# A change to a kernel

A Trainium2 kernel in raw Bass. Each change is traced through the code before it is run; then its result is given, and at the end why.

## The inputs

From the reference program:

~~~python
D_MODEL = 1024
BATCH = 1
SEQ = 512
DEPTH = 1
N_BRANCH = 4
MIX = D_MODEL // 4
ML_HEADS = 4
ML_DH = MIX // ML_HEADS
ML_CHUNK = 64
GLA_HEADS = 4
GLA_DH = MIX // GLA_HEADS
GLA_RANK = 16
GLA_TAU = 16.0
GLA_CHUNK = 16
CONF_WIDTH = 31
SC_WIDTH = 3
FFN_WIDTH = 3
FFN_HIDDEN = ((8 * D_MODEL // 3 + 255) // 256) * 256
EPS = 1e-6
IN_SPLITS = (
    ("ml_q", MIX), ("ml_k", MIX), ("ml_v", MIX), ("ml_o", MIX),
    ("ml_i", ML_HEADS), ("ml_f", ML_HEADS),
    ("gla_q", MIX), ("gla_k", MIX), ("gla_v", MIX), ("gla_r", MIX), ("gla_a", GLA_RANK),
    ("conf", 2 * MIX),
    ("sc", 3 * MIX),
    ("gate", N_BRANCH * D_MODEL),
)
IN_WIDTH = sum(w for _, w in IN_SPLITS)
POOL_WIDTH = D_MODEL // 2
POOL_GROUPS = 4
POOL_GROUP_DIM = POOL_WIDTH // POOL_GROUPS
POOL_WINDOWS = (2, 4, 8, 16)
N_HEADS = 8
HEAD_DIM = 64
ATTN_WIDTH = N_HEADS * HEAD_DIM
ROT_DIM = HEAD_DIM // 4
ROPE_THETA = 500000.0
IDX_HEADS = 8
IDX_DIM = 64
TOPK_MAX = 256
Q_BLOCK = 128
def setup_inputs(seed=0):
    out = dict(first_inputs(seed))
    for name, value in second_inputs(seed + 1).items():
        if name != "x":
            out[name + "_2"] = value
    return out
def setup_inputs(seed=0):
    import zlib
    import numpy as np
    out = dict(_drawn_inputs(seed))
    spreads = {}
    factors = {'tm_post_g': 3.066,
     'cm_post_g': 3.112,
     'ml_i_bias': 64.0,
     'ml_norm_g': 7.443,
     'gla_a_bias': 6.866,
     'gla_norm_g': 6.089,
     'conf_dw_b': 8.0,
     'conf_ln_g': 6.412,
     'conf_ln_b': 34.152,
     'conf_out_b': 25.09,
     'merge_gate_b': 8.0,
     'conv_b_2': 4.422,
     'norm_mix_g_2': 2.955,
     'norm_ffn_g_2': 3.384}
    for name, (base, spread) in spreads.items():
        noise = np.random.default_rng([zlib.crc32(name.encode()), seed]).standard_normal(out[name].shape)
        drawn = base * np.exp(spread * noise) if base else spread * noise
        out[name] = __import__('jax').numpy.asarray(drawn.astype(out[name].dtype))
    for name, factor in factors.items():
        out[name] = (out[name] * factor).astype(out[name].dtype)
    return out
~~~

## The kernel

This version passes the check below. Parts that the changes do not touch are left out, as marked.

~~~python
import numpy as np
import concourse.bass as bass
from concourse import mybir
from contextlib import ExitStack
FP32 = mybir.dt.float32
F32R = mybir.dt.float32r
U32 = mybir.dt.uint32
ALU = mybir.AluOpType
ACT = mybir.ActivationFunctionType
AX = mybir.AxisListType
P = 128
D = 1024
S = 512
KT = D // P
# ... lines 15 to 17 left out
HD = 64
# ... lines 19 to 28 left out
TOPK = S // 4
# ... lines 30 to 98 left out
        self.bank, self.n, self.full = bank, n, None
class Tiles:
# ... lines 101 to 113 left out
    def number(self, full):
        n = [0] * 8
        for t, times in self.order:
            if t.full is None:
# ... lines 118 to 120 left out
GATE_OF = {"y3": "gate3", "y2": "gate2", "y0": "gate0", "y1": "gate1", "yp": "gp", "ya": "ga"}
ORDER = {0: tuple(range(8)), 1: tuple(range(8)), 2: (7, 0, 1, 2, 3, 4, 5, 6), 3: tuple(range(8))}
def program(nc, A, out):
    ctx = ExitStack()
    with ctx:
# ... lines 126 to 128 left out
        def sem(name):
            if name not in sems:
                sems[name] = ctx.enter_context(nc.semaphore(name))
            return sems[name]
# ... lines 133 to 145 left out
        rstd = sb("rstd", [P, S])
# ... lines 147 to 152 left out
        bank = [ctx.enter_context(nc.psum_tensor(f"bank{b}", [P, 512], FP32)) for b in range(8)]
# ... lines 154 to 171 left out
        gates, merged = area(0, KT, S), area(KT * S, KT, S)
# ... lines 173 to 231 left out
        def wait_full(eng, t, i=0):
            s, n, step = t.full
            eng.wait_ge(s, n + i * step)
        def wait_read(eng, t, i=0):
            eng.wait_ge(read[t.bank], t.n + i)
# ... lines 237 to 241 left out
        def release(ins, t):
            ins.then_inc(read[t.bank], 1)
# ... lines 244 to 252 left out
        U, unit = {}, 0
        for name, n in [("sc", 3), ("conf", 2), ("ifa", 1), ("ml", 4), ("gate3", 4), ("y3", 1), ("gla", 4),
                        ("gate2", 4), ("y2", 1), ("gate0", 4), ("y0", 1), ("gate1", 4), ("y1", 1),
                        ("wo", 4), ("up1", FT), ("down1", FT // 2),
                        ("pool", 2), ("q", 2), ("k", 2), ("v", 2), ("iq", 2), ("ikw", 1), ("gp", 4), ("yp", 2),
                        ("ga", 4), ("ya", 2), ("wo2", 4), ("up2", FT), ("down2", FT // 2)]:
# ... lines 259 to 271 left out
        def ga_step(n):
            return n // 2 if n < 16 and n % 2 else None
        READ_FIRST = (7, 0, 1, 2, 3, 4, 5, 6)
        tiles, T = Tiles(), {}
# ... lines 276 to 328 left out
        for name, n in (("q", 2), ("k", 4), ("v", 4), ("iq", 4), ("ikw", 1)):
# ... lines 330 to 334 left out
        for name in ("gp", "yp"):
            take(name, GEMM, 8)
        take("ga", GEMM[:3], 8)
        take("o", HOLD + GEMM[3:], TT)
        for n in range(HEADS + 4):
# ... lines 340 to 343 left out
            if out_step(n) is not None:
                take("oT", AUX)
        take("ya", GEMM, 8)
        take("wo2", GEMM, 8)
        take("ss5", HOLD)
        take("up2", GEMM, 4, FT // 2)
        take_all("down2")
        take("fin", tuple(range(8)), 2 * TT)
        for name, per, step in [(n, 2, 1) for n in ("sc", "conf", "ml", "gla", "gate0", "gate1", "gate2", "gate3", "wo", "pool", "q", "k",
                                                    "v", "iq", "gp", "ga", "wo2")] + \
                [("up1", 2, 2), ("up2", 2, 2), ("ifa", 1, 1), ("ikw", 1, 1), ("yp", 4, 1), ("ya", 4, 1)] + \
# ... lines 355 to 369 left out
        def _(sp):
# ... lines 371 to 433 left out
            cols(U["ikw"], w2, KT, C_IK, IKW)
            column_units("gp", w2, C_GATE2)
            column_units("yp", A["w_pool_proj_2"][0], 0, 2, 4)
            column_units("ga", w2, C_GATE2 + D)
            column_units("ya", A["w_attn_proj_2"][0], 0, 2, 4)
            column_units("wo2", A["w_out_2"][0], 0)
# ... lines 440 to 445 left out
        def _(pool):
# ... lines 447 to 449 left out
            pool.dma_start(gl_low[:, S:S + MIX], A["gla_w_a2"][0]).then_inc(sem("bias_in"), 16)
            pool.memset(eps, EPS).then_inc(sem("eps_set"), 1)
            pool.memset(one, 1.0).then_inc(sem("eps_set"), 1)
            wait_full(pool, T["xT"][KT - 1])
            pool.memset(sc_z[:, :, 0:2], 0.0).then_inc(sem("pads"), 1)
            wait_full(pool, T["ada0"][0])
            pool.memset(cf_u[:, :, 0:30], 0.0).then_inc(sem("pads"), 1)
            def lo(u):
                pool.wait_ge(hi_done, u + 1)
                pool.tensor_tensor(w_lo[u % 2][:, :], raw[u % 2][:, :], w_hi[u % 2][:, :].bitcast(FP32), ALU.subtract)\
                    .then_inc(parted[u % 2], 1)
            for u in range(U["gate2"] + 1):
                lo(u)
            for k in range(2):
                wait_read(pool, T["gla"][4 + k])
            wait_read(pool, T["ml_qk"][MH * TT - 1])
            wait_read(pool, T["ml_qk"][MH * TT - 2])
            for n in range(MT * TT):
                t, j = divmod(n, TT)
                if n:
                    wait_full(pool, T["gl_u"][n - 1])
                for hh in range(2):
                    h = 2 * t + hh
                    pool.tensor_tensor(tbuf[:, hh, :].rearrange("p (c d) -> p c d", c=CPT),
                                       gl_v[:, j, h * HD:(h + 1) * HD].unsqueeze(1).broadcast_to([P, CPT, HD]),
                                       const("chunk_of").unsqueeze(2).broadcast_to([P, CPT, HD]), ALU.mult)\
                        .then_inc(sem("gl_placed"), 1)
            for u in range(U["y2"], U["up1"] + 1):
                lo(u)
            def hidden(n, conv_done):
                pool.nop().then_inc(sem("hid" + n), 1)
                with pool.Fori(0, FT // 2) as i:
                    for k in range(2):
                        pool.wait_ge(sem("silu" + n), i * 2 + k + 1)
                        conv_done(k, 1, i)
                        pool.tensor_tensor(work[:, bass.ds(i * (2 * S) + k * S, S)], cbuf[:, k, 0, :], cbuf[:, k, 1, :],
                                           ALU.mult).then_inc(sem("hid" + n), 1)
            def conv1_done(k, part, i):
                wait_read(pool, T["up1"][2 * k + part], i)
            def conv2_done(k, part, i):
                pool.wait_ge(sem("conv2"), i * 4 + (2 * k + part + 1))
            hidden("1", conv1_done)
            pool.wait_ge(sem("ss4_sum"), 1)
            pool.dma_start(pool_w[:, :, :], A["pool_w_2"][0].rearrange("g c d -> c g d")).then_inc(sem("pool_w_in"), 16)
            pool.dma_start(cst[:, N_CONST - 2 * S:N_CONST], A["consts"][:, N_CONST:]).then_inc(sem("rope_in"), 16)
            pool.memset(pool_t[:, 0, 0:16], 0.0).then_inc(sem("pads"), 1)
            lo(U["q"])
            pool.wait_ge(sem("rope_in"), 16)
            wait_read(pool, T["ss4"][0])
            for name in ("rope_cos", "rope_sin"):
                pool.tensor_tensor(const(name), const(name), rstd[:, :], ALU.mult).then_inc(sem("rope_scaled"), 1)
            pool.wait_ge(sem("rope_scaled"), 2)
            for n in range(13):
                if n < 8 and n % 2 == 0:
                    lo(U["q"] + n // 2 + 1)
                if n == 8:
                    lo(U["v"] + 1)
                    lo(U["v"] + 2)
                if n >= 8 and n % 2 == 0:
# ... lines 509 to 515 stand in the diff
            hidden("2", conv2_done)
        @block.scalar
        def _(act):
            ch = Chain(act, "act_step")
            vector_load(act, 0)
            def split(u, i=0, units=0):
                act.wait_ge(loaded[u % 2], loaded_at(u) + (i * 16 if units else 0))
                if u >= 2:
                    act.wait_ge(w_used, u - 1 + i)
                act.activation(w_hi[u % 2][:, :], raw[u % 2][:, :], ACT.Copy).then_inc(hi_done, 1)
            sqn = [0]
            def square(src):
                n = sqn[0]
                if n >= 2:
                    act.wait_ge(sem("sq_used"), n - 1)
                sqn[0] += 1
                return act.activation(sq[:, n % 2, :], src, ACT.Square)
            def squares(k):
                for c in range(KT):
                    act.wait_ge(sem("x_ready"), KT * k + c + 1)
                    c = ORDER[k][c]
                    square(x[:, c, :]).then_inc(sem("sq_ready"), 1)
            def log_and_exp():
                act.preload_act_table_set("natural_log_exp_and_others")
            def rsqrt(t):
                wait_full(act, t)
                ch.link(act.activation(rstd[:, :], bank[t.bank][:, :], ACT.Ln, bias=eps))
                act.activation(rstd[:, :], rstd[:, :], ACT.Exp, scale=-0.5).then_inc(read[t.bank], 1)
            hn = [0]
            def norm_hi(shift=None):
                for c in range(KT):
                    hn[0] += 1
                    act.wait_ge(sem("h_t"), hn[0])
                    b = 0.0 if shift is None else mod[:, shift + c:shift + c + 1]
                    act.activation(h_hi[:, c, :], tbuf[:, c % 2, :], ACT.Identity, bias=b).then_inc(sem("h_hi"), 1)
            def y_split(src, k, n):
                act.wait_ge(sem("y_src"), n)
                act.activation(y_hi[:, k, :], src, ACT.Copy).then_inc(sem("y_hi"), 1)
            def out_of(t, dst, func, **kw):
                wait_full(act, t)
                src = bank[t.bank][:, :]
                if len(dst.shape) == 3:
                    src = src[:, 0:dst.shape[1] * dst.shape[2]].rearrange("p (a b) -> p a b", a=dst.shape[1])
                release(act.activation(dst, src, func, **kw), t)
            def gate_step(name, c, bias, u, used):
                split(u + 1)
                for k in range(2):
                    cc = 2 * c + k
                    if used is not None:
                        wait_read(act, T[used][cc])
                    out_of(T[name][cc], gates[:, cc, :], ACT.Sigmoid, **({} if bias is None else {"bias": col("merge_gate_b", bias + cc)}))
            wait_read(act, T["vec"][0])
            act.activation(c_act, col("c", 0, KT), ACT.Silu).then_inc(sem("c_act"), 1)
            log_and_exp()
            for c in range(KT):
                wait_full(act, T["xT"][c])
                act.activation(x[:, c, :], bank[T["xT"][c].bank][:, :], ACT.Copy).then_inc(sem("x_ready"), 1)
                act.wait_ge(sem("x_ready"), c + 1)
                act.nop().then_inc(read[T["xT"][c].bank], 1)
# ... lines 575 to 600 left out
            release(act.activation(ml_rows[0:MH, 2, :], ml_rows[0:MH, 2, :], ACT.Ln, bias=1.0), t)
            u = U["ml"]
            for k, (dst, func, scale) in enumerate(((ml_q, ACT.Copy, HEAD_SCALE), (ml_k, ACT.Copy, 1.0), (None, None, None),
                                                    (ml_o, ACT.Sigmoid, 1.0))):
                split(u + k + 1)
                if dst is not None:
# ... lines 607 to 612 left out
            def raw_gate(name, cc, bias=None):
                out_of(T[name][cc], gates[:, cc, :], ACT.Identity, **({} if bias is None else {"bias": col("merge_gate_b", bias + cc)}))
            def open_gates(name):
                for cc in range(KT):
                    wait_read(act, T[name][cc])
                    act.activation(gates[:, cc, :], gates[:, cc, :], ACT.Sigmoid).then_inc(sem(f"{name}_open"), 1)
            act.wait_ge(sem("ml_cols"), 1)
            act.activation(ml_mt, ml_mt, ACT.Exp, scale=-1.0).then_inc(sem("ml_floor"), 1)
            for n in range(MH * TT):
                h, j = divmod(n, TT)
                N = S - j * P
# ... lines 624 to 628 left out
                release(act.activation(tbuf[:, n % 2, 0:N], bank[T["ml_d"][n].bank][:, 0:N], ACT.Exp,
# ... lines 630 to 632 left out
                if n - 2 in GATE3_AFTER:
                    raw_gate("gate3", GATE3_AFTER[n - 2], 3 * KT)
# ... lines 635 to 643 left out
            for cc in (6, 7):
                raw_gate("gate3", cc, 3 * KT)
            open_gates("gate3")
# ... lines 647 to 680 left out
            def gate2(tiles):
                for cc in tiles:
                    if cc % 2 == 0:
                        split(U["gate2"] + cc // 2 + 1)
                    wait_read(act, T["y3"][cc])
                    raw_gate("gate2", cc, 2 * KT)
            def gla_squares(c):
# ... lines 688 to 693 left out
                release(act.activation(gl_sq, bank[t.bank][:, :], ACT.Square), t)
# ... lines 695 to 699 left out
            open_gates("gate2")
# ... lines 701 to 722 left out
                    act.wait_ge(sem("added"), KT * n + c + 1)
# ... lines 724 to 790 left out
            for n, c in enumerate(READ_FIRST):
                t = T["down1"][c]
                wait_full(act, t)
                ins = summed_square(1, n, bank[t.bank][:, :])
                ins.then_inc(sem("y_sq"), 1)
                if n == 0:
                    release(act.activation(ybuf[:, c, :], bank[t.bank][:, :], ACT.Copy), t)
            rsqrt(T["ss3"][0])
            for c in range(KT):
                act.wait_ge(sem("x_ready"), 2 * KT + c + 1)
                act.activation(h_hi[:, c, :], x[:, c, :], ACT.Identity, scale=col("norm_mix_g_2", c)).then_inc(sem("h_hi"), 1)
                if c == 0:
                    split(U["pool"] + 1)
                act.activation(ybuf[:, c, :], x[:, c, :], ACT.Square).then_inc(sem("x_sq"), 1)
            split(U["q"])
            rsqrt(T["ss4"][0])
            t = T["rstd_tok"][0]
            wait_full(act, t)
            ch.link(act.activation(rstd_tok, bank[t.bank][:, 0:TT], ACT.Ln, bias=eps))
            release(act.activation(rstd_tok, rstd_tok, ACT.Exp, scale=-0.5), t)
            split(U["q"] + 1)
            rn = [0]
            def rotary():
                n = rn[0]
                if n >= 2:
                    act.wait_ge(sem("roped"), n - 1)
                rn[0] += 1
                return n % 2
            for name, scale in (("q", HEAD_SCALE), ("k", 1.0)):
                for c in range(4):
                    if (name, c) == ("q", 2):
                        for g in range(POOL_G):
                            t = T["pl"][g]
                            wait_full(act, t)
                            act.activation(y_hi[:, g, :], bank[t.bank][:, :], ACT.Identity, scale=col("pool_scale_2", g)).then_inc(sem("y_hi"), 1)
                    if c % 2 == 0 and (name, c) != ("q", 0):
                        split(U[name] + c // 2 + 1)
                    k = rotary()
                    out_of(T[name][c], tbuf[:, k, :], ACT.Copy, scale=scale)
            for c in range(2):
                split(U["v"] + c + 1)
            for c in range(4):
                if c % 2 == 0:
                    split(U["iq"] + c // 2 + 1)
                k = rotary()
                out_of(T["iq"][c], tbuf[:, k, :], ACT.Copy)
            split(U["ikw"] + 1)
            t = T["ikw"][0]
            wait_full(act, t)
            k = rotary()
            act.activation(gl_low[0:NH2, 0:S], bank[t.bank][HD:HD + NH2, :], ACT.Copy, scale=float(NH2) ** -0.5)
            act.activation(tbuf[0:HD, k, :], bank[t.bank][0:HD, :], ACT.Copy)
            release(act.activation(tbuf[HD:P, k, :], bank[t.bank][0:HD, :], ACT.Copy), t)
            def indexer(qt):
                N = (qt + 1) * P
                for h in range(NH2):
                    n = (qt - 1) * NH2 + h
                    t = T["idx"][n]
                    wait_full(act, t)
                    if n >= 2:
                        act.wait_ge(sem("idx_used"), n - 1)
                    else:
# ... lines 853 to 873 stand in the diff
                act.activation(at_s[:, n % 2, 0:N], at_s[:, n % 2, 0:N], ACT.Exp, bias=at_m[:, n % 16:n % 16 + 1],
                               accum_out=at_sum[:, n % 16:n % 16 + 1]).then_inc(sem("at_exp"), 1)
            def at_turned(n):
                N, t = (n // NH2 + 1) * P, T["pt"][n]
                wait_full(act, t)
                if n >= 2:
                    act.wait_ge(sem("at_pv"), n - 1)
                release(act.activation(at_pt[:, n % 2, 0:N], bank[t.bank][:, 0:N], ACT.Copy), t)
            for n in range(HEADS + 4):
                if n < HEADS:
# ... lines 884 to 889 stand in the diff
                    qt = out_step(n)
                    t = T["oT"][qt]
                    wait_full(act, t)
# ... lines 893 to 899 stand in the diff
            for c in range(4):
                split(U["wo2"] + c + 1)
                for n in (2 * c, 2 * c + 1):
                    act.wait_ge(sem("x_ready"), 3 * KT + n + 1)
                    if n < KT - 1:
                        summed_square(2, n, x[:, n, :]).then_inc(sem("x5_sq"), 1)
            act.wait_ge(w_used, U["up2"])
            for c in range(KT):
                act.activation(h_hi[:, c, :], x[:, c, :], ACT.Identity, scale=col("norm_ffn_g_2", c)).then_inc(sem("h_hi"), 1)
                if c == 3:
                    summed_square(2, KT - 1, x[:, KT - 1, :]).then_inc(sem("x5_sq"), 1)
            rsqrt(T["ss5"][0])
            ffn("2", ("conv_w_2/0", "conv_w_2/1", "conv_w_2/2"), "conv_b_2")
            log_and_exp()
            for n in range(2 * TT):
                t = T["fin"][n]
                wait_full(act, t)
                act.activation(h_hi[:, n, :], bank[t.bank][:, :], ACT.Square, accum_out=fin_s[:, n:n + 1]).then_inc(sem("fin_sq"), 1)
            act.wait_ge(sem("fin_sum"), 1)
            r = fin_s[:, 2 * TT:3 * TT]
            ch.link(act.activation(r, r, ACT.Ln, scale=1.0 / D, bias=eps))
            act.activation(r, r, ACT.Exp, scale=-0.5).then_inc(sem("fin_rstd"), 1)
        @block.tensor
        def _(pe):
            def weights_ready(u, i=0):
                pe.wait_ge(parted[u % 2], u // 2 + 1 + i)
            def three(dst, u, at, n, hi, lo, first, last):
                s = u % 2
                pe.matmul(dst, w_hi[s][:, at:at + n], hi, start=first, stop=False)
                pe.matmul(dst, w_hi[s][:, at:at + n], lo, start=False, stop=False)
                return pe.matmul(dst, w_lo[s][:, at:at + n], hi, start=False, stop=last)
            def three_v(dst, u, at, n, hi, lo, first, last):
                s = u % 2
                pe.matmul(dst, hi, w_hi[s][:, at:at + n], start=first, stop=False)
                pe.matmul(dst, lo, w_hi[s][:, at:at + n], start=False, stop=False)
                return pe.matmul(dst, hi, w_lo[s][:, at:at + n], start=False, stop=last)
            def ada_columns(t, n, first):
                if n == first:
                    wait_free(pe, t)
                alone = n in ADA_BY_PE
                if alone:
                    pe.wait_ge(sem(f"ada_in{n}"), 16)
                    pe.wait_ge(sem("c_act"), 1)
                else:
                    pe.wait_ge(sem("ada_summed"), summed(n))
                for k in range(2):
                    at = 2 * (n - first) + k
                    for r in range(KT if alone else 1):
                        mm = pe.matmul(bank[t.bank][:, at:at + 1], ada_place(n)[:, r, k * P:(k + 1) * P],
                                       c_act[:, r:r + 1] if alone else one, start=r == 0, stop=r == KT - 1 or not alone)
                mm.then_inc(sem("ada_turned"), 1)
            hseen = [0]
            def column_unit(u, tl, kt=KT, hi=h_hi, lo=h_lo, j=0, rows=P, fresh=False, at=0):
                weights_ready(u, j)
                C = UNIT // kt
                for n, t in enumerate(tl):
                    wait_free(pe, t, j)
                    for k in range(kt):
                        if fresh and n == 0:
                            pe.wait_ge(sem("h_ready"), hseen[0] + k + 1)
                        mm = three(bank[t.bank][0:rows, :], u, k * C + (at + n) * P, rows, hi[:, k, :], lo[:, k, :], k == 0, k == kt - 1)
# ... lines 961 to 1030 left out
            def ml_scores(h, j):
                n = h * TT + j
                t, N, lo = T["ml_d"][n], S - j * P, (h % 2) * HD
# ... lines 1034 to 1038 left out
                done(pe.matmul(bank[t.bank][:, 0:N], ml_k[lo:lo + HD, h // 2, j * P:(j + 1) * P], ml_q[lo:lo + HD, h // 2, j * P:S],
# ... lines 1040 to 1063 left out
            for cc in (6, 7):
                column_tile("gate3", cc)
# ... lines 1066 to 1161 left out
            def ffn(n):
# ... lines 1163 to 1165 left out
                else:
                    column_unit(up, T["up2"][0:1], fresh=True)
# ... lines 1168 to 1170 left out
                    column_unit(up, T["up2"][1:2], at=1)
# ... lines 1172 to 1255 left out
            column_unit(U["ikw"], T["ikw"], rows=P)
            wait_read(pe, T["ikw"][0])
            swap()
            turn(T["iwT"][0], [(qt * NH2, gl_low[0:NH2, qt * P:(qt + 1) * P]) for qt in range(TT)])
            def indexer(qt):
                pe.wait_ge(sem("roped"), 13)
                for h in range(NH2):
                    t, lo = T["idx"][(qt - 1) * NH2 + h], (h % 2) * HD
                    wait_free(pe, t)
                    done(pe.matmul(bank[t.bank][:, 0:(qt + 1) * P], iq[lo:lo + HD, h // 2, qt * P:(qt + 1) * P],
                                   ik[lo:lo + HD, 0:(qt + 1) * P], start=True, stop=True), t)
# ... lines 1267 to 1273 left out
            gate_two("gp", 0, 2)
            indexer(2)
            gate_two("gp", 2, 4)
            indexer(3)
            pe.wait_ge(sem("y_lo"), 8 + POOL_G)
            proj_units("yp")
            def scores(n):
                qt, h = divmod(n, NH2)
                lo = (h % 2) * HD
                t = T["s"][n]
                wait_free(pe, t)
                done(pe.matmul(bank[t.bank][:, 0:(qt + 1) * P], at_q[lo:lo + HD, h // 2, qt * P:(qt + 1) * P],
                               at_k[lo:lo + HD, h // 2, 0:(qt + 1) * P], start=True, stop=True), t)
# ... lines 1287 to 1300 left out
            for n in range(HEADS + 4):
# ... lines 1302 to 1307 left out
                if ga_step(n) is not None:
                    column_tile("ga", ga_step(n))
                if out_step(n) is not None:
# ... lines 1311 to 1314 left out
            proj_units("ya")
            for c in range(4):
                column_unit(U["wo2"] + c, T["wo2"][2 * c:2 * c + 2], fresh=c == 0)
# ... lines 1318 to 1323 left out
        def _(dve):
            ch = Chain(dve, "dve_step")
            def lo(u, i=0):
                dve.wait_ge(hi_done, u + 1 + i)
                dve.tensor_tensor(w_lo[u % 2][:, :], raw[u % 2][:, :], w_hi[u % 2][:, :].bitcast(FP32), ALU.subtract)\
                   .then_inc(parted[u % 2], 1)
            hn = [0]
            def norm_lo(ss, gains, shift=None):
                wait_read(dve, T[ss][0])
                for c in range(KT + 1):
                    if c < KT:
                        if c >= 2:
                            dve.wait_ge(sem("h_ready"), hn[0])
                        dve.scalar_tensor_tensor(out=tbuf[:, c % 2, :], in0=x[:, c, :], scalar=gains[:, c:c + 1], in1=rstd[:, :],
                                                 op0=ALU.mult, op1=ALU.mult).then_inc(sem("h_t"), 1)
                    if c:
# ... lines 1340 to 1342 left out
                        dve.scalar_tensor_tensor(out=h_lo[:, k, :], in0=tbuf[:, k % 2, :],
                                                 scalar=0.0 if shift is None else mod[:, shift + k:shift + k + 1],
# ... lines 1345 to 1349 left out
            def take_vectors(g):
                t, n = T["vec"][g], sum(m for _, m in VECTORS[g])
                wait_full(dve, t)
                release(dve.tensor_copy(par[:, g * P:g * P + n], bank[t.bank][:, 0:n]), t)
            take_vectors(0)
            dve.wait_ge(sem("c_act"), 1)
            def ada_sum(n, unit):
                dve.wait_ge(sem(f"ada_in{n % 8}"), 16 * (n // 8 + 1))
                ch.link(dve.tensor_scalar(unit[:, 0, :], unit[:, 0, :], c_act[:, 0:1], None, ALU.mult))
                for k in range(1, KT):
                    ins = dve.scalar_tensor_tensor(out=unit[:, 0, :], in0=unit[:, k, :], scalar=c_act[:, k:k + 1], in1=unit[:, 0, :],
# ... lines 1361 to 1364 left out
            def ada_out(t, at, n):
                wait_full(dve, t)
                release(dve.tensor_tensor(mod[:, at:at + n], bank[t.bank][:, 0:n], col("ada_b", at, n), ALU.add), t)
# ... lines 1368 to 1380 left out
            for c in range(2):
# ... lines 1382 to 1384 left out
                release(dve.tensor_tensor(sc_z[:, c, 2:2 + S], bank[t.bank][:, :], sc_c[:, c, :], ALU.mult), t)
# ... lines 1386 to 1393 left out
            for c in range(2):
# ... lines 1395 to 1397 left out
                release(dve.tensor_tensor(sc_acc[:, c, :], bank[t.bank][:, :], sc_acc[:, c, :], ALU.mult), t)
# ... lines 1399 to 1401 left out
            for c in range(2):
# ... lines 1403 to 1405 left out
                release(dve.tensor_tensor(cf_u[:, c, 30:30 + S], bank[t.bank][:, :], cf_s[:, c, :], ALU.mult), t)
# ... lines 1407 to 1411 left out
            def conf_taps(a, b):
                for tap in range(a, b):
                    for c in range(2):
                        dve.wait_ge(ch.sem, ch.n - 1)
                        ins = dve.scalar_tensor_tensor(out=cf_acc[:, c, :], in0=cf_u[:, c, tap:tap + S], scalar=col("conf_dw_w", tap * MT + c),
# ... lines 1417 to 1437 left out
            for c in range(2):
# ... lines 1439 to 1443 left out
                release(ins, t)
            t = T["cf_mu"][0]
            wait_full(dve, t)
            for c in range(2):
                ins = dve.tensor_tensor(cf_acc[:, c, :], cf_acc[:, c, :], bank[t.bank][:, :], ALU.subtract)
# ... lines 1449 to 1457 left out
            def ml_weights(h, j):
# ... lines 1459 to 1461 left out
                release(dve.tensor_tensor(ml_p[:, h % 2, j, j * P:S], bank[T["ml_qk"][n].bank][:, 0:N], tbuf[:, n % 2, 0:N], ALU.mult),
                        T["ml_qk"][n])
            def ml_divide(h):
# ... lines 1465 to 1471 left out
                release(dve.tensor_tensor(ml_h[:, :, h * HD:(h + 1) * HD], v[:, :, 0:HD], ml_d.unsqueeze(2).broadcast_to([P, TT, HD]),
                                          ALU.mult), t)
            dve.wait_ge(sem("ml_floor"), 1)
            for h in range(MH):
                for j in range(TT):
                    ml_weights(h, j)
                    if h * TT + j == CF_VAR_AT + 1:
                        wait_read(dve, T["cf_var"][0])
                        for c in range(2):
                            dve.scalar_tensor_tensor(out=cf_acc[:, c, :], in0=cf_acc[:, c, :], scalar=col("conf_ln_g", c), in1=rstd[:, :],
# ... lines 1482 to 1495 left out
            for c in range(MT):
# ... lines 1497 to 1499 left out
                release(dve.scalar_tensor_tensor(out=ml_q[:, c, :], in0=bank[t.bank][:, :], scalar=col("ml_norm_g", c), in1=ml_o[:, c, :],
# ... lines 1501 to 1504 left out
            def product(c):
                return rstd[:, :] if c % 3 == 2 else tbuf[:, c % 3, :]
# ... lines 1507 to 1509 left out
                dve.tensor_tensor(merged[:, c, :], merged[:, c, :], product(c), ALU.add).then_inc(sem("added"), 1)
            def gated(name, bias=None, first=False):
                for c in range(KT):
                    t = T[name][c]
                    wait_full(dve, t)
                    if GATE_OF[name] in ("gate3", "gate2", "gp", "ga"):
# ... lines 1516 to 1520 left out
                        dve.wait_ge(sem("added"), gn[0] - 1)
                    ins = dve.scalar_tensor_tensor(out=dst, in0=bank[t.bank][:, :], scalar=0.0 if bias is None else col(bias, c),
                                                   in1=gates[:, c, :], op0=ALU.add, op1=ALU.mult)
                    release(ins, t)
# ... lines 1525 to 1531 left out
            for c in range(MT):
                t = T["gl_z"][c]
                dve.wait_ge(sem("gl_ln"), c + 1)
                release(dve.tensor_scalar(gl_bs[:, c, :], bank[t.bank][:, :], col("gla_a_bias", c), 0.0, ALU.add, ALU.min), t)
# ... lines 1536 to 1544 left out
            for c in range(MT):
# ... lines 1546 to 1548 left out
                ins = dve.tensor_tensor(gl_k[:, c, :], gl_k[:, c, :], gl_e[:, 1, :], ALU.mult)
# ... lines 1550 to 1552 left out
            for c in range(2):
                t = T["gla"][4 + c]
                wait_full(dve, t)
                release(dve.tensor_copy(gl_v[:, 2 * c:2 * c + 2, :], bank[t.bank][:, :].rearrange("p (a b) -> p a b", a=2)), t)
            for c in range(MT):
                t = T["gl_kdT"][c]
                wait_full(dve, t)
                release(dve.tensor_copy(gl_kdt[:, c, :], bank[t.bank][:, :]), t)
# ... lines 1561 to 1564 left out
            def gla_norm(c):
                wait_read(dve, T["gl_ms"][c])
                ch.link(dve.scalar_tensor_tensor(out=gl_o, in0=gl_o, scalar=col("gla_norm_g", c), in1=rstd[:, :], op0=ALU.mult, op1=ALU.mult))
                wait_read(dve, T["gla"][6 + c])
                dve.tensor_tensor(gl_k[:, c, :], gl_o, gl_r[:, c, :], ALU.mult).then_inc(sem("y_src"), 1)
            for c in range(MT):
                if c:
                    wait_full(dve, T["gl_o"][c - 1])
                for j in range(TT):
                    if c == 0 and j in (1, 3):
                        lo(U["gate2"] + (j + 1) // 2)
                    t = T["gl_u"][c * TT + j]
                    wait_full(dve, t)
                    release(dve.tensor_copy(gl_u[:, :, j * CPT:(j + 1) * CPT].rearrange("p e k -> p k e"),
# ... lines 1579 to 1587 left out
                for hh in range(2):
                    n = 2 * c + hh
                    if n == 1:
                        lo(U["gate2"] + 3)
# ... lines 1592 to 1595 left out
                    release(dve.copy_predicated(gl_at[:, :, :], const("block_causal").bitcast(U32).unsqueeze(1).broadcast_to([P, TT, P]),
# ... lines 1597 to 1632 left out
            def residual(ss, k, order):
                wait_read(dve, T[ss][0])
                for n in range(KT + 1):
                    if n < KT:
                        c = order[n]
                        ch.tick(dve.scalar_tensor_tensor(out=ybuf[:, c, :], in0=ybuf[:, c, :], scalar=gain[:, k, c:c + 1], in1=rstd[:, :],
# ... lines 1639 to 1645 left out
            def ffn(n, taps):
# ... lines 1647 to 1654 left out
                def up_units(i, last=False):
                    for k in range(2):
                        lo(up + k + 1, i * 2)
                        if last:
                            part_lo(k)
                        if deferred:
                            for part in range(2):
                                t = T["up2"][2 * k + part]
                                wait_full(dve, t, i)
                                release(dve.tensor_tensor(scaled[:, k, part, :], bank[t.bank][:, :], rstd[:, :], ALU.mult), t)
                        for tap in (1, 0):
                            for part in range(2):
# ... lines 1667 to 1674 left out
                                ins = dve.scalar_tensor_tensor(out=c[:, back:S], in0=src[:, 0:S - back], scalar=w,
# ... lines 1676 to 1680 left out
                                else:
                                    release(ins, t)
# ... lines 1683 to 1685 left out
                lo(down + 1)
                lo(down + 2)
                part_lo(2)
                with dve.Fori(0, 4) as i:
                    for d in (2, 3):
                        lo(down + d + 1, i * 2)
                        part_lo(d + 1, i * 2)
                if down + FT // 2 < N_UNITS:
                    lo(down + FT // 2)
# ... lines 1695 to 1704 left out
            for c in range(KT):
                t = T["down1"][c]
                ins = dve.scalar_tensor_tensor(out=ybuf[:, c, :], in0=ybuf[:, c, :] if c == 7 else bank[t.bank][:, :], scalar=gain[:, 3, c:c + 1],
                                               in1=rstd[:, :], op0=ALU.mult, op1=ALU.mult)
                if c == 7:
                    ins.then_inc(sem("y7_scaled"), 1)
                else:
                    release(ins, t)
                if c:
                    low_part(c - 1, col("norm_mix_g_2", 0, KT))
                if c == 3:
                    lo(U["pool"] + 1)
# ... lines 1717 to 1729 left out
            for g in range(POOL_G):
# ... lines 1731 to 1734 left out
                release(dve.tensor_tensor(pool_t[:, 0, 16:16 + S], bank[t.bank][:, :], rstd[:, :], ALU.mult), t)
# ... lines 1736 to 1750 left out
            for g in range(POOL_G):
                t = T["pl"][g]
                wait_full(dve, t)
                dve.wait_ge(sem("y_hi"), 8 + g + 1)
                ins = dve.scalar_tensor_tensor(out=y_lo[:, g, :], in0=bank[t.bank][:, :], scalar=col("pool_scale_2", g),
                                               in1=y_hi[:, g, :].bitcast(FP32), op0=ALU.mult, op1=ALU.subtract)
                ins.then_inc(sem("y_lo"), 1)
                dve.wait_ge(sem("y_lo"), 8 + g + 1)
                dve.nop().then_inc(read[t.bank], 1)
            rn = [0]
            def rope(dst):
                n = rn[0]
                t = T["rope"][n]
                wait_full(dve, t)
                release(dve.tensor_tensor(dst, bank[t.bank][:, :], const("rope_sin"), ALU.mult), t)
                wait_read(dve, t)
                dve.wait_ge(sem("rope_kept"), n + 1)
                dve.tensor_tensor(dst, dst, tbuf[:, n % 2, :], ALU.add).then_inc(sem("roped"), 1)
                rn[0] += 1
            dve.wait_ge(sem("rope_scaled"), 2)
            wait_read(dve, T["rstd_tok"][0])
            for name, dst in (("q", at_q), ("k", at_k)):
                for c in range(4):
                    rope(dst[:, c, :])
            for k in range(2):
                for c in range(2):
                    t = T["v"][2 * k + c]
                    wait_full(dve, t)
                    for m in range(2):
                        ins = dve.tensor_scalar(at_v[:, 2 * c + m, k * 256:(k + 1) * 256], bank[t.bank][:, m * 256:(m + 1) * 256],
                                                rstd_tok[:, 2 * c + m:2 * c + m + 1], None, ALU.mult)
                    release(ins, t)
            for c in range(4):
                rope(iq[:, c, :])
            rope(ik)
            t = T["iwT"][0]
            wait_full(dve, t)
            release(dve.tensor_tensor(iw_t.rearrange("p (a b) -> p a b", a=TT), bank[t.bank][:, 0:TT * NH2].rearrange("p (a b) -> p a b", a=TT),
                                      rstd_tok.unsqueeze(2).broadcast_to([P, TT, NH2]), ALU.mult), t)
            wait_read(dve, t)
            def indexer(qt):
                N = (qt + 1) * P
                acc = sq[:, qt % 2, 0:N]
                for h in range(NH2):
                    n = (qt - 1) * NH2 + h
                    wait_read(dve, T["idx"][n])
                    w = iw_t[:, qt * NH2 + h:qt * NH2 + h + 1]
                    if h == 0:
                        ins = dve.tensor_scalar(acc, tbuf[:, n % 2, 0:N], w, None, ALU.mult)
                    else:
                        ins = dve.scalar_tensor_tensor(out=acc, in0=tbuf[:, n % 2, 0:N], scalar=w, in1=acc, op0=ALU.mult, op1=ALU.add)
                    ins.then_inc(sem("idx_used"), 1)
                    dve.wait_ge(sem("idx_used"), n + 1)
                ch.link(dve.tensor_tensor(acc[:, qt * P:N], acc[:, qt * P:N], const("causal_qk"), ALU.add))
            best = small[:, 240:248]
            def top_rounds(qt, a, b):
                N = (qt + 1) * P
                acc = sq[:, qt % 2, 0:N]
                for _ in range(a, b):
                    ch.link(dve.max(best, acc))
# ... lines 1811 to 1829 stand in the diff
                qt = n // NH2
                N = (qt + 1) * P
                t, m = T["s"][n], at_m[:, n % 16:n % 16 + 1]
                wait_full(dve, t)
                if n >= 2:
                    wait_full(dve, T["pt"][n - 2])
                release(dve.tensor_tensor_reduce(at_s[:, n % 2, 0:N], bank[t.bank][:, 0:N], masks[qt], 1.0, 4.0 * NEG, ALU.add, ALU.max, m), t)
                wait_read(dve, t)
                dve.tensor_scalar(m, m, -1.0, None, ALU.mult).then_inc(sem("at_max"), 1)
            def at_scaled(qt):
                t = T["o"][qt]
                wait_full(dve, t)
                s = at_sum[:, (qt % 2) * NH2:(qt % 2) * NH2 + NH2]
                ch.link(dve.reciprocal(s, s))
                if qt >= 2:
                    wait_full(dve, T["oT"][qt - 2])
                ins = dve.tensor_tensor(tbuf[:, qt % 2, :].rearrange("p (h e) -> p h e", h=NH2), bank[t.bank][:, :].rearrange("p (h e) -> p h e", h=NH2),
                                        s.unsqueeze(2).broadcast_to([P, NH2, HD]), ALU.mult)
                release(ins, t)
                wait_read(dve, t)
                dve.nop().then_inc(sem("o_scaled"), 1)
            def at_lo(qt):
                t = T["oT"][qt]
                dve.wait_ge(sem("y_hi"), 8 + POOL_G + qt + 1)
                tok = slice(qt * P, (qt + 1) * P)
                dve.tensor_tensor(y_lo[:, :, tok], bank[t.bank][:, :].rearrange("p (a b) -> p a b", a=4), y_hi[:, :, tok].bitcast(FP32),
                                  ALU.subtract).then_inc(sem("y_lo"), 1)
                dve.wait_ge(sem("y_lo"), 8 + POOL_G + qt + 1)
                dve.nop().then_inc(read[t.bank], 1)
            for n in range(HEADS + 4):
                if n < HEADS:
# ... lines 1861 to 1874 stand in the diff
                for k in range(2):
                    t = T["wo2"][2 * c + k]
                    wait_full(dve, t)
                    n = 2 * c + k
                    dve.tensor_tensor(x[:, n, :], bank[t.bank][:, :], x[:, n, :], ALU.add).then_inc(sem("x_ready"), 1)
                    dve.wait_ge(sem("x_ready"), 3 * KT + n + 1)
                    dve.nop().then_inc(read[t.bank], 1)
                    if n >= 2:
                        dve.wait_ge(sem("x5_sq"), n)
                        add_square(n - 1, n == 2, sq[:, (n - 1) % 2, :])
            for c in range(KT):
                low_part(c, col("norm_ffn_g_2", 0, KT))
            wait_read(dve, T["ss5"][0])
            ffn("2", ("conv_w_2/0", "conv_w_2/1"))
            for c in range(KT):
                t = T["down2"][c]
                wait_full(dve, t)
                dve.tensor_tensor(x[:, c, :], bank[t.bank][:, :], x[:, c, :], ALU.add).then_inc(sem("x_ready"), 1)
                dve.wait_ge(sem("x_ready"), 4 * KT + c + 1)
                dve.nop().then_inc(read[t.bank], 1)
            dve.wait_ge(sem("gain_in"), 16)
            dve.wait_ge(sem("fin_sq"), 2 * TT)
            dve.tensor_tensor(fin_s[:, 2 * TT:3 * TT], fin_s[:, 0:TT], fin_s[:, TT:2 * TT], ALU.add).then_inc(sem("fin_sum"), 1)
            dve.wait_ge(sem("fin_rstd"), 1)
            for tt in range(TT):
                for k in range(2):
                    t = T["fin"][tt + TT * k]
                    release(dve.scalar_tensor_tensor(out=o_tok[:, tt, k * S:(k + 1) * S], in0=bank[t.bank][:, :], scalar=fin_s[:, 8 + tt:9 + tt],
                                                     in1=gain_final[:, k * S:(k + 1) * S], op0=ALU.mult, op1=ALU.mult), t)
                for k in range(2):
                    wait_read(dve, T["fin"][tt + TT * k])
                dve.nop().then_inc(sem("out_ready"), 1)
_INS = ["x", "c", "ada_w", "ada_b", "tm_pre_g", "tm_post_g", "cm_pre_g", "cm_post_g", "w_in", "ml_i_bias", "ml_f_bias", "ml_norm_g",
        "w_ml_out", "gla_w_a2", "gla_a_bias", "gla_norm_g", "w_gla_out", "conf_dw_w", "conf_dw_b", "conf_ln_g", "conf_ln_b",
        "w_conf_out", "conf_out_b", "sc_dw_w", "w_sc_out", "merge_gate_b", "w_o", "ffn_w_up", "ffn_dw_w", "ffn_w_down",
        "norm_mix_g_2", "w_in_2", "pool_w_2", "pool_scale_2", "w_pool_proj_2", "w_attn_proj_2", "w_out_2", "norm_ffn_g_2",
        "w_up_2", "conv_w_2", "conv_b_2", "w_down_2", "norm_final_g_2"]
def kernel(**inputs):
    import concourse.bacc as bacc
    from concourse.bass_utils import run_bass_kernel_spmd
    nc = bacc.Bacc("TRN2", target_bir_lowering=False, num_devices=1)
    arrays, args = {}, {}
    for name in _INS:
        a = np.ascontiguousarray(inputs[name])
        arrays[f"in_{name}"] = a
        args[name] = nc.dram_tensor(f"in_{name}", a.shape, mybir.dt.from_np(a.dtype), kind="ExternalInput").ap()
    arrays["in_consts"] = shape_constants()
    args["consts"] = nc.dram_tensor("in_consts", (P, N_CONST + 2 * S), FP32, kind="ExternalInput").ap()
    out = nc.dram_tensor("out", (1, S, D), FP32, kind="ExternalOutput").ap()
    program(nc, args, out)
    return run_bass_kernel_spmd(nc, [arrays], core_ids=[0]).results[0]["out"]
~~~

## The check

Each version is built for the chip and then run in the instruction-level simulator with its race detector on. The run must end, and the outputs must be finite and agree with the reference within bounds. A version can fail by a data race, a semaphore race, a deadlock, NaN or inf, wrong values, a read of memory that it has not written, or a refusal by the build. The simulator fills memory that was never written with NaN and refuses most reads of bytes that still belong to an earlier tile. The race detector takes semaphore waits and drains, with what follows from them, as order. Queue order serves between TensorE's matmuls and transposes, except in the row-tile case below; on another engine it does not order a compute instruction's write after an earlier compute instruction's read, whatever the distance. It also counts as data races, when nothing orders them, two engines on one PSUM bank and 32-partition quadrant, reads included; two matmuls from different row tiles of one tiling mode into one bank and quadrant; and two Pool instructions in which different Q7 cores both read or both write the same 16 partitions, the cores being counted from each operand's start partition. A wait on an engine's compute instruction covers its earlier compute instructions. Most reads of SBUF or PSUM bytes last written under another tensor's name are refused, padding included.

## Change 1, to the kernel above

~~~diff
--- before.py
+++ after.py
@@ -509,7 +509,17 @@
                     lo(U["iq"] + (n - 8) // 2 + 1)
                 wait_full(pool, T["rope"][n])
                 pool.tensor_tensor(tbuf[:, n % 2, :], tbuf[:, n % 2, :], const("rope_cos"), ALU.mult).then_inc(sem("rope_kept"), 1)
-            for u in range(U["ikw"] + 2, U["up2"] + 1):
+            def scaled_gate(name, cc):
+                wait_read(pool, T[name][cc])
+                pool.tensor_tensor(gates[:, cc, :], gates[:, cc, :], rstd[:, :], ALU.mult).then_inc(sem(f"{name}_scaled"), 1)
+            for name, after in (("gp", "yp"), ("ga", "ya")):
+                for c in range(4):
+                    lo(U[name] + c + 1)
+                    for k in range(2):
+                        scaled_gate(name, 2 * c + k)
+                lo(U[after] + 1)
+                lo(U[after] + 2)
+            for u in range(U["wo2"] + 1, U["up2"] + 1):
                 lo(u)
             pool.wait_ge(sem("x_ready"), 4 * KT)
             pool.dma_start(gain_final, A["norm_final_g_2"].partition_broadcast(P)).then_inc(sem("gain_in"), 16)
@@ -853,21 +863,23 @@
                         act.wait_ge(sem("roped"), 13)
                     release(act.activation(tbuf[:, n % 2, 0:N], bank[t.bank][:, 0:N], ACT.Relu, scale=HEAD_SCALE), t)
             def open_gate(name, cc):
-                wait_read(act, T[name][cc])
+                act.wait_ge(sem(f"{name}_scaled"), cc + 1)
                 act.activation(gates[:, cc, :], gates[:, cc, :], ACT.Sigmoid).then_inc(sem(f"{name}_open"), 1)
             indexer(1)
             for c in range(2):
                 split(U["gp"] + c + 1)
                 for k in range(2):
-                    open_gate("gp", 2 * c + k)
+                    raw_gate("gp", 2 * c + k)
             indexer(2)
             for c in range(2, 4):
                 split(U["gp"] + c + 1)
                 for k in range(2):
-                    open_gate("gp", 2 * c + k)
+                    raw_gate("gp", 2 * c + k)
             indexer(3)
             for c in range(2):
                 split(U["yp"] + c + 1)
+            for cc in range(KT):
+                open_gate("gp", cc)
             def at_exponentials(n):
                 N = (n // NH2 + 1) * P
                 act.wait_ge(sem("at_max"), n + 1)
@@ -884,6 +896,10 @@
                     at_exponentials(n)
                 if 1 <= n <= HEADS:
                     at_turned(n - 1)
+                if n and ga_step(n - 1) is not None:
+                    cc = ga_step(n - 1)
+                    wait_read(act, T["yp"][cc])
+                    raw_gate("ga", cc)
                 if ga_step(n) is not None and ga_step(n) % 2 == 0:
                     split(U["ga"] + ga_step(n) // 2 + 1)
                 if out_step(n) is not None:
@@ -893,7 +909,8 @@
                     act.activation(y_hi[:, :, qt * P:(qt + 1) * P], bank[t.bank][:, :].rearrange("p (a b) -> p a b", a=4), ACT.Copy)\
                         .then_inc(sem("y_hi"), 1)
             split(U["ya"] + 1)
-            open_gates("ga")
+            for cc in range(KT):
+                open_gate("ga", cc)
             split(U["ya"] + 2)
             merged_hi(3)
             log_and_exp()
@@ -1811,19 +1828,11 @@
                     ch.link(dve.match_replace(out=acc, in_to_replace=best, in_values=acc, imm_value=TAKEN))
                 if b == TOPK // 8:
                     ch.link(dve.tensor_scalar(masks[qt], acc, 0.5 * TAKEN, NEG, ALU.is_gt, ALU.mult))
-            def scaled_gate(name, cc):
-                t = T[name][cc]
-                wait_full(dve, t)
-                release(dve.tensor_tensor(gates[:, cc, :], bank[t.bank][:, :], rstd[:, :], ALU.mult), t)
             ch.link(dve.tensor_copy(masks[0], const("causal_qk")))
             indexer(1)
-            for c in range(4):
-                top_rounds(1, 4 * c, 4 * c + 4)
-                scaled_gate("gp", c)
+            top_rounds(1, 0, TOPK // 8)
             indexer(2)
-            for c in range(4):
-                top_rounds(2, 4 * c, 4 * c + 4)
-                scaled_gate("gp", 4 + c)
+            top_rounds(2, 0, TOPK // 8)
             indexer(3)
             gated("yp", first=True)
             def at_maximum(n):
@@ -1861,14 +1870,11 @@
                     at_maximum(n)
                 if n < TOPK // 8:
                     top_rounds(3, n, n + 1)
-                if n and ga_step(n - 1) is not None:
-                    cc = ga_step(n - 1)
-                    wait_read(dve, T["yp"][cc])
-                    scaled_gate("ga", cc)
                 if out_step(n + 2) is not None:
                     at_scaled(out_step(n + 2))
                 if out_step(n) is not None:
                     at_lo(out_step(n))
+            dve.wait_ge(sem("ga_scaled"), KT)
             gated("ya")
             merged_lo()
             for c in range(4):
~~~

### Trace

1. Hunks, in diff order.
- Pool: the loop `range(U["ikw"] + 2, U["up2"] + 1)` is split. Between the `lo` calls, Pool now runs `scaled_gate`, which does `gates[:, cc, :] *= rstd` after `wait_read(pool, T[name][cc])` and increments `gp_scaled` or `ga_scaled`.
- ACT: `open_gate` waits on `{name}_scaled` at `cc + 1`. Where gp gates were opened, `raw_gate` now copies PSUM to `gates`. All eight gp sigmoids come after `indexer(3)` and the yp splits.
- ACT attention loop: at `ga_step(n - 1)`, `wait_read(act, T["yp"][cc])`, then `raw_gate("ga", cc)`.
- ACT tail: `open_gates("ga")` becomes eight `open_gate("ga", cc)` calls.
- DVE: `scaled_gate` is removed, top rounds run in one piece, the ga block is gone, and `wait_ge(sem("ga_scaled"), KT)` precedes `gated("ya")`.

2. Units in the Pool loop. The name list gives ikw 1, gp 4, yp 2, ga 4, ya 2, wo2 4. With U["ikw"] = k: gp = k+1, yp = k+5, ga = k+7, ya = k+11, wo2 = k+13. The old range began at k+2. The new order does k+2..k+5, then k+6 and k+7, then k+8..k+11, then k+12 and k+13, then k+14 up to up2. Nothing is skipped or repeated, so each `parted` count is unchanged. Unit gp itself is parted at n = 12 by `lo(U["iq"] + 3)`, since iq has two units and ikw one.

3. Can gp deadlock between Pool, ACT and PE? ACT: `indexer(1)`, split gp+1, raw 0 and 1, split gp+2, raw 2 and 3, `indexer(2)`, split gp+3, raw 4 and 5, split gp+4, raw 6 and 7. Pool: lo gp+1, scale 0 and 1, lo gp+2, scale 2 and 3, and so on. Raw 0 and 1 need unit gp, already parted. Split gp+2 needs `w_used` at U["gp"]+1, which is unit gp finished. Raw 2 and 3 need lo gp+1, which Pool runs before any scaling. The last trip is alike: raw 6 and 7 need unit gp+3, parted at c = 2, ahead of scales 4 and 5. PE places two gp units before `indexer(2)` and two after, matching ACT. No cycle.

4. Can yp be caught by the later sigmoids? `split(U["yp"] + 2)` needs unit yp consumed, which is four tiles. `GEMM[:3]` and `GEMM[3:]`, the latter part of the banks for "o", leave open whether GEMM has more than three banks. If there are four, yp 0..3 follow gp 4..7, which ACT has already read. If there were only three, yp 3 would wait for DVE to read yp 0, which waits for `gp_open`, which comes after that split. The left-out bank constants decide. However, `take("up2", GEMM, 4, FT // 2)` holds four tiles per repeated pass, and slicing off `GEMM[:3]` with the rest added to HOLD is pointless for three banks. Four or more is the reading, and the suspicion closes on it. Pool reaches lo yp at c = 3, before scales 6 and 7, so PE can start yp independently of the sigmoids.

5. Does DVE still move? Its `indexer(1)`, top rounds, `indexer(2)`, top rounds and `indexer(3)` now hold no gate wait of their own. ACT's `indexer(2)` waits on `idx_used`, which DVE supplies. TOPK = 128, so `top_rounds(qt, 0, 16)` has b == TOPK // 8 and builds the mask once, as the old fourth group of four did.

6. Data order on `gates` for gp. The ACT write carries `release`, an increment of `read[bank]`. Pool waits for t.n on that semaphore, then multiplies in place. ACT waits `gp_scaled` at cc+1 and applies Sigmoid. `gated("yp")` belongs to the group treated specially for gp; its wait lines are left out, but their `gp_open` count still rises once per cc in order. Can another increment of `read[bank]` satisfy Pool's wait early? The bank's next tile is written only after the ACT release, so its reader increments later. Each new semaphore has one incrementing engine.

7. Is gp's earlier write hazardous? ACT writes `gates` after its `indexer(1)`, whose tiles follow PE's `wait_ge(sem("roped"), 13)`. That covers all DVE ropes, earlier DVE work, and the Pool cosine products through `rope_kept`. The area layout is left out, so other aliases are not seen. The first layer's gate readers are long finished.

8. The ga trips. `ga_step(n)` is n // 2 for odd n below 16. PE issues cc = 0 at n = 1, 3 at n = 7, 7 at n = 15; ACT raw-copies cc at n = 2, 8, 16. `wait_read(act, T["yp"][cc])` covers the DVE instruction that read the old `gates[:, cc, :]`, because `release(ins, t)` in `gated` is on it. The write after read is closed.
Bank reuse: cc = 3 at PE n = 7 needs cc = 0 read, done by ACT at n = 2. Splits of ga+1..ga+4 fall at n = 1, 5, 9, 13.

9. Pool on ga: lo ga+1 (split n = 1), scales 0 and 1 (raw at n = 2, 4), lo ga+2 (split n = 5), needed by PE at n = 9. Middle: lo ga+3 (split n = 9) is needed by PE at n = 13, after scales 2 and 3 at ACT n = 6, 8. Last: lo ga+4 = ya (split n = 13), scales 6 and 7 after ACT n = 14, 16. Then lo ya+1 follows `split(U["ya"] + 1)`, which ACT issues before the ga sigmoids. Those need only `ga_scaled` 8, reached before lo ya+1. The cycle question closes at every trip. Some PE attention lines are left out, but the tile ACT wants at n is issued at PE n - 1.

10. Can `rstd` be overwritten under Pool? `product(c)` returns `rstd` for c % 3 == 2, so `gated("ya")` writes it at c = 2 and 5. Pool's reads of it for ga end at `ga_scaled` = 8, and DVE waits for KT = 8 first. `gated("yp", first=True)` cannot write it, since the kernel before the change reads `rstd` for ga afterwards. The next ACT `rsqrt` is ss5, after `gated("ya")`. Closed.

11. Operand legality. Pool's `scaled_gate` touches `gates` and `rstd`, both SBUF fp32 with 512 columns from partition 0. The Trainium skill says GpSimd cannot access PSUM, and the PSUM read is on ACT instead. It also says core k works on its own 16 partitions, so neighbouring Pool instructions starting at partition 0 do not cross cores. `raw_gate` with no bias gives an Identity activation from PSUM. Two semaphores are added; the total cannot be formed.

12. Removed DVE waits on gp and ga full. DVE's later writes keep their own waits: `wait_full(dve, T["pt"][n - 2])` before `at_s`, oT before `tbuf` reuse, yp and ya full in `gated`. The arithmetic is still sigmoid(bank × rstd).

13. Weighing. No fault follows from the printed lines. The riskiest new access is Pool's read of `rstd` against DVE's product writes, closed by `dve.wait_ge(sem("ga_scaled"), KT)`; next is the ACT overwrite of `gates` for ga, closed by `wait_read(act, T["yp"][cc])`. Residual risk lies in the left-out bank list and area layout. The forecast is a pass.

Verdict before the run: it passes the check (chance of passing: 87 in 100).

### Result

The version passed the check.

## Why change 1 passed

A near version failed with a data race:

~~~text
RaceCondition: Single-core race (core 0)
WRITE(rstd) without proper synchronization with prior op READ(rstd) which is Pool instruction #141, but this WRITE is only synchronized with Pool instructions through #139.
Prior Instruction I-693 :  PL TensorTensor wait:S[bank_read1]>=49 out=[dt.float32@work_set+3584:[[17936, 128], [1, 512]]] in=[dt.float32@work_set+3584:[[17936, 128], [1, 512]], dt.float32@rstd_set:[[512, 128], [1, 512]]] op=AluOpType.mult  update:S[ga_scaled]++1
[cut]
~~~

From that version to this one:

~~~diff
--- before.py
+++ after.py
@@ -1875,4 +1875,5 @@
                 if out_step(n) is not None:
                     at_lo(out_step(n))
+            dve.wait_ge(sem("ga_scaled"), KT)
             gated("ya")
             merged_lo()
~~~

The fragile place is `rstd`. The change moves its ga reads from DVE to Pool, while DVE still reuses it as scratch: `product(c)` returns `rstd[:, :]` when `c % 3 == 2`, so at c = 2 and 5 of `gated("ya")`.

Pool's last ga reads are the multiplies for cc = 6 and 7. `dve.wait_ge(sem("ga_scaled"), KT)` waits for all eight, so every read ends before the first write.

The near version lacks only that line. Its message names a `WRITE(rstd)` against Pool #141, a multiply that increments `ga_scaled`. Its column 3584 is 7 × 512, hence cc = 7 with `gates` at `area(0, KT, S)`. The unnamed write is likely the c = 2 product. The order through #139 is likely `lo(U["ga"] + 4)`, which is unit ya: the matmuls wait for it and DVE waits for their tiles, while both last multiplies come later.

Before the change DVE made those reads itself and released them. DVE's later waits on its own instructions, such as `wait_read(dve, t)` in `at_maximum`, covered them before `gated("ya")`. The deciding rule is the checker's: only semaphore waits and drains, with what follows from them, order two engines. The Trainium skill agrees that engines synchronize only through semaphores. The simulator pass does not settle the chip.

The trace in hindsight. The forecast was right. Step 10 decided it: it found the writes at c = 2 and 5 and the wait for KT = 8, exactly what the near version's message shows to be needed. Recounted: 13 ropes, raw ga copies at n = 2, 8, 16, splits at 1, 5, 9, 13, and 16 top rounds all agree. Step 4 guessed that GEMM holds four or more banks, and steps 6 and 7 met left-out gate waits and the area layout. The pass settles, for the simulator only, the doubts about a cycle through yp, the aliases and the semaphore total.

To carry over. When reads of a buffer move to another engine and its old engine later reuses it as scratch, check for a wait covering the last moved read; a wait on a tile or an earlier unit may stop short of it.
